# A change to a kernel

A Trainium2 kernel in raw Bass. Each change is traced through the code before it is run; then its result is given, and at the end why.

## The inputs

From the reference program:

~~~python
D_MODEL = 1024
BATCH = 1
SEQ = 512
DEPTH = 1
N_MEM = 256
D_MIX = D_MODEL
D_HYENA = D_MIX // 2
HYENA_GROUPS = 8
HYENA_ORDER = 2
D_MLSTM = D_MIX - D_HYENA
MLSTM_HEADS = 4
MLSTM_HEAD_DIM = D_MLSTM // MLSTM_HEADS
MLSTM_CHUNK = 64
FILTER_BANDS = 16
FILTER_EMB = 1 + 2 * FILTER_BANDS
FILTER_HIDDEN = 64
FILTER_DIRS = 2
FILTER_CH = HYENA_ORDER * FILTER_DIRS * D_HYENA
FILTER_OUT_SCALE = 0.05
DECAY_TARGET = 1e-2
SHORT_DECAY_PCT = 0.3
LONG_DECAY_PCT = 1.5
XATTN_HEADS = 4
XATTN_HEAD_DIM = D_MODEL // XATTN_HEADS
D_FF = 4 * D_MODEL
EPS = 1e-6
HY_COLS = (HYENA_ORDER + 1) * D_HYENA
ML_QK_COLS = 2 * D_MLSTM
ML_GATE_COLS = 4 * MLSTM_HEADS
D_IN_PROJ = HY_COLS + ML_QK_COLS + 2 * D_MLSTM + ML_GATE_COLS
CHUNK = 64
CONV_WIDTH = D_MODEL
CONV_GROUPS = 16
CONV_K = 3
LRU_WIDTH = D_MODEL
LRU_HEADS = 16
LRU_HEAD_DIM = LRU_WIDTH // LRU_HEADS
LRU_CONV_K = 4
LRU_C = 8.0
D_FF_2 = ((-(-8 * D_MODEL // 3)) + 255) // 256 * 256
RMS_EPS = 1e-6
def setup_inputs(seed=0):
    out = dict(first_inputs(seed))
    for name, value in second_inputs(seed + 1).items():
        if name != "x":
            out[name + "_2"] = value
    return out
def setup_inputs(seed=0):
    import zlib
    import numpy as np
    out = dict(_drawn_inputs(seed))
    spreads = {}
    factors = {'hy_filt_freq1': 8.0,
     'hy_filt_freq2': 8.0,
     'hy_norm_g': 4.124,
     'ml_conv_b': 4.245,
     'ml_norm_g': 3.862,
     'norm_x_g': 8.0,
     'norm_mem_g': 8.0,
     'norm_ff_g': 2.793,
     'lru_ba_2': 24.096,
     'lru_bx_2': 8.0,
     'gate_bias_2': 8.0,
     'ln2_g_2': 4.804}
    for name, (base, spread) in spreads.items():
        noise = np.random.default_rng([zlib.crc32(name.encode()), seed]).standard_normal(out[name].shape)
        drawn = base * np.exp(spread * noise) if base else spread * noise
        out[name] = jnp.asarray(drawn.astype(out[name].dtype))
    for name, factor in factors.items():
        out[name] = (out[name] * factor).astype(out[name].dtype)
    return out
~~~

## The kernel

This version passes the check below. Parts that the changes do not touch are left out, as marked.

~~~python
import math
from contextlib import ExitStack
import numpy as np
import concourse.bass as bass
from concourse import mybir
F32 = mybir.dt.float32
F32R = mybir.dt.float32r
ALU = mybir.AluOpType
ACT = mybir.ActivationFunctionType
AX = mybir.AxisListType
P = 128
T = 512
TT = T // P
D = 1024
KT = D // P
MEM = 256
# ... lines 17 to 30 stand in the diff
S_FF = S_XO + N_SQ
S_IN = S_FF + N_FF
S_MG = S_IN + N_IN
S_WO2 = S_MG + N_MG
# ... lines 35 to 44 stand in the diff
E_FF = E_XO + N_SQ
E_IN = E_FF + N_FF
E_MG = E_IN + N_IN
# ... lines 48 to 55 stand in the diff
           ("hy_g", 4), ("ml_g", 4), ("fb1", 1), ("fr1", 1), ("fb2", 1), ("fr2", 1), ("not0", 4))
COL = {}
_n = 0
# ... lines 59 to 68 stand in the diff
    def add(self, ins):
        ins.then_inc(self.sem, 1)
        self.n += 1
    def sync(self):
        self.eng.wait_ge(self.sem, self.off + self.n)
    def loop(self, times, per):
        return _ChainLoop(self, times, per)
class _ChainLoop:
    def __init__(self, chain, times, per):
        self.chain, self.times, self.per = chain, times, per
# ... lines 79 to 91 left out
def build(nc, A, out):
    ctx = ExitStack()
    with ctx:
        def at(name, cols, offset, dt=F32):
            return nc.alloc_sbuf_tensor_at("m_" + name, [P, cols], dt, offset=SBUF0 + offset)
# ... lines 97 to 104 stand in the diff
        YH = at("YH", KT * T, 160 * KB, F32R)
        YL = at("YL", KT * T, 176 * KB, F32R)
# ... lines 107 to 109 left out
        w3 = at("w3", 4 * T, 80 * KB)
        decay = at("decay", TT * T, 88 * KB)
# ... lines 112 to 138 stand in the diff
        K = at("K", KT * MEM, 48 * KB)
        V = at("V", 2 * D, 56 * KB)
        Q = at("Q", KT * T, 136 * KB)
        PR = at("PR", 2 * TT * MEM, 112 * KB)
        PT = at("PT", 2 * T, 120 * KB)
# ... lines 144 to 152 left out
        pA = at("pA", T + 2, 167 * KB)
        t2 = [at(f"t2_{i}", T, (170 + 2 * i) * KB) for i in range(11)]
# ... lines 155 to 169 stand in the diff
            return const[:, bass.ds(k + COL[name], 1)]
        ps = ctx.enter_context(nc.psum_tensor("ps", [P, 8, T], F32))
        def tile(buf, k):
            return buf[:, k * T:(k + 1) * T]
# ... lines 174 to 176 left out
        def dtile(buf, k):
            return buf[:, bass.ds(k * T, T)]
        def f(ap):
            return ap.bitcast(F32)
        landed = [sem(f"landed{i}") for i in range(RING)]
        hi_ready = sem("hi_ready")
        lo_ready = sem("lo_ready")
        pe_done = sem("pe_done")
        evac = sem("evac")
# ... lines 186 to 189 left out
        ld_skip = sem("ld_skip")
        ld_sel = sem("ld_sel")
        ld_mem = sem("ld_mem")
        dchain = sem("dchain")
# ... lines 194 to 204 left out
        norm_rstd = sem("norm_rstd")
# ... lines 206 to 213 stand in the diff
        g_rows = sem("g_rows")
        g_em = sem("g_em")
        g_cols = sem("g_cols")
        g_colsv = sem("g_colsv")
        m_qk = sem("m_qk")
        m_row = sem("m_row")
        m_arg = sem("m_arg")
        m_exp = sem("m_exp")
# ... lines 222 to 229 stand in the diff
        y_back = sem("y_back")
        mixed = sem("mixed")
        z_ready = sem("z_ready")
# ... lines 233 to 260 left out
        sp_exp = sem("sp_exp")
# ... lines 262 to 267 stand in the diff
            def load(n, slot):
                sp.dma_start(raw[:, slot * STRIP:(slot + 1) * STRIP], A["strips"][n]).then_inc(landed[slot], 16)
            for n in range(RING):
                load(n, n)
# ... lines 272 to 284 stand in the diff
                sp.dma_start(out[k], tile(h, k)).then_inc(stored, 16)
            sp.wait_ge(stored, 16 * KT)
        @block.gpsimd
        def _(pool):
            def low(slot):
                c = slice(slot * STRIP, (slot + 1) * STRIP)
                nc.gpsimd.tensor_tensor(w_lo[:, c], raw[:, c], f(w_hi[:, c]), ALU.subtract).then_inc(lo_ready, 1)
            full, rest = divmod(N_STRIPS, RING)
            with pool.Fori(0, full) as i:
                for u in range(RING):
                    pool.wait_ge(hi_ready, i * RING + u + 1)
                    low(u)
            for u in range(rest):
                pool.wait_ge(hi_ready, full * RING + u + 1)
                low(u)
        @block.tensor
        def _(pe):
            def three(dst, slot, k, xh, xl, first, last):
                c = slice(slot * STRIP + k * P, slot * STRIP + (k + 1) * P)
                pe.matmul(dst, w_hi[:, c], xh, start=first, stop=False)
                pe.matmul(dst, w_hi[:, c], xl, start=False, stop=False)
                return pe.matmul(dst, w_lo[:, c], xh, start=False, stop=last)
            def strip(n, slot, bank, xh, xl, kt=KT, taken=None, needs=None, counts=None, width=T):
                pe.wait_ge(lo_ready, n + 1)
                if taken is not None:
                    pe.wait_ge(evac, taken)
                if needs is not None:
                    pe.wait_ge(*needs)
                for k in range(kt):
                    if counts is not None:
                        pe.wait_ge(counts[0], counts[1] + (k + 1))
                    mm = three(ps[:, bank, 0:width], slot, k, xh[:, k * width:(k + 1) * width],
                               xl[:, k * width:(k + 1) * width], k == 0, k == kt - 1)
                mm.then_inc(pe_done, 1)
# ... lines 319 to 331 left out
            for tt in range(TT):
                for u in range(4):
# ... lines 334 to 340 left out
                    for mt in range(2):
                        for k in range(KT):
# ... lines 343 to 347 left out
                            mm = pe.matmul(dst, NL[:, a], w_hi[:, c], start=False, stop=(k == KT - 1))
# ... lines 349 to 353 left out
                for g in range(4):
                    mm = pe.matmul(ps[:, 4 + g, :], hid[0:64, tt * P:(tt + 1) * P],
                                   w3[0:64, g * T:(g + 1) * T], start=True, stop=True)
                mm.then_inc(f_tap, 1)
            pe.wait_ge(evac, E_SPEC)
            pe.wait_ge(f_pair, 2 * TT)
            for s in range(N_SPEC):
                n = S_SPEC + s
                pe.wait_ge(lo_ready, n + 1)
                if s >= 2:
                    pe.wait_ge(evac, E_SPEC + s - 1)
                for part in range(2 if s < 4 else 1):
                    for o in range(2):
                        for k in range(TT):
# ... lines 368 to 444 stand in the diff
                    if q >= 2:
                        pe.wait_ge(mixed, count0 + q - 1)
                    for tt in range(TT):
# ... lines 448 to 460 stand in the diff
                        for part in range(2):
                            for k in range(TT):
                                mm = three(ps[:, (j % 2) * 2 + part, :], n % RING, part * TT + k,
                                           tile(ZH, k), tile(ZL, k), k == 0, k == TT - 1)
                    else:
# ... lines 466 to 470 left out
                        for tt in range(TT):
                            for part in range(2):
                                b = (j % 2) * 2 + part
                                mm = three(ps[:, 4 + tt, :], n % RING, part * TT + tt, tile(QH, b), tile(QL, b),
                                           j == 0 and part == 0, j == 3 and part == 1)
                    mm.then_inc(pe_done, 1)
# ... lines 477 to 528 left out
            with pe.Fori(0, 4) as i:
                for v in range(2):
                    for u in range(6):
# ... lines 532 to 540 left out
                        for g in range(2):
                            mm = three(ps[:, 4 + g, :], s, g, uH[:], uL[:], True, True)
# ... lines 543 to 550 left out
            for size in FFN_CHUNKS:
# ... lines 552 to 556 left out
                with pe.Fori(0, 2) as i:
                    for u in range(4):
                        strip(i * 4 + (s + u), (s + u) % RING, u, FH, FL, kt=size, taken=i * 4 + (e + u - 3),
                              counts=(hidden, 32 + done) if u == 0 else None)
                s, e, done = s + 8, e + 8, done + size
# ... lines 562 to 580 stand in the diff
            def squares(first, times):
                with act.Fori(0, times) as i:
                    for u in range(4):
                        ahead_in(i, 4, first + u)
            act.dma_start(feat[:], A["feat"]).then_inc(ld_filt, 16)
            act.dma_start(const[:], A["const"]).then_inc(ld_filt, 16)
            act.dma_start(memf[:], A["mem"]).then_inc(ld_mem, 16)
            act.dma_start(w3[0:64, :], A["w3"]).then_inc(ld_filt, 16)
            act.dma_start(decay[:], A["decay"]).then_inc(ld_filt, 16)
# ... lines 590 to 599 left out
            for k in range(KT):
                act.dma_start(tile(x_in, k), A["x"][k]).then_inc(ld_x, 16)
            for s in range(N_SPEC):
                ahead(S_SPEC + s)
                act.wait_ge(pe_done, S_SPEC + s + 1)
                for part in range(2 if s < 4 else 1):
                    for o in range(2):
                        dst = HB[:, o * T:(o + 1) * T] if s == 4 else tile((Hc, Hs)[part], o * TT + s)
                        ins = act.activation(dst, ps[:, (s % 2) * 4 + part * 2 + o, :], ACT.Copy)
                        if o == 1 and (part == 1 or s == 4):
                            ins.then_inc(evac, 1)
# ... lines 611 to 652 stand in the diff
            act.wait_ge(mixed, 8)
            act.dma_start(h[:].rearrange("p (k t) -> p k t", k=KT), A["x"].rearrange("k p t -> p k t")
# ... lines 655 to 658 left out
            def exps(hd):
# ... lines 660 to 663 left out
                for tt in range(TT):
                    c = b * TT * MEM + tt * MEM
                    act.activation(PR[:, c:c + MEM], ps[:, b * 6 + tt // 2, (tt % 2) * MEM:(tt % 2 + 1) * MEM],
                                   ACT.Exp, bias=misc[:, b * 16 + 4 + tt:b * 16 + 5 + tt], scale=1.0 / 16,
                                   accum_out=misc[:, b * 16 + 8 + tt:b * 16 + 9 + tt]).then_inc(s_exp, 1)
# ... lines 669 to 725 left out
        def _(dve):
# ... lines 727 to 814 left out
            for tt in range(TT):
                for u in range(4):
                    n = tt * 4 + u
                    dve.wait_ge(pe_done, n + 1)
                    if n < 8:
                        dst, src = K[:, n * MEM:(n + 1) * MEM], ps[:, u, 0:MEM]
                    else:
                        dst = V[:].rearrange("p (a d) -> p a d", a=2)[:, :, (n - 8) * P:(n - 7) * P]
                        src = ps[:, u, 0:MEM].rearrange("p (a d) -> p a d", a=2)
                    dve.tensor_copy(dst, src).then_inc(evac, 1)
# ... lines 825 to 832 left out
            dve.sem_inc(norm_sum, 1)
# ... lines 834 to 862 stand in the diff
                q = slice(32 * d, 32 * d + 4)
                ch.add(dve.tensor_tensor(gF[g, d * T:(d + 1) * T], ps[q, 0, :], rstd[q, :], ALU.mult))
                q = slice(64 + 32 * d, 68 + 32 * d)
                ins = dve.tensor_tensor(gA[g, d * T:(d + 1) * T], ps[q, 0, :], rstd[q, :], ALU.mult)
                if d:
                    ins.then_inc(evac, 1)
                else:
# ... lines 870 to 882 stand in the diff
            def rows(buf, d):
# ... lines 884 to 890 left out
            for d in range(2):
                ch.add(dve.tensor_tensor_scan(rows(gE, d), rows(gA, d), rows(gA, d), 0.0, ALU.max, ALU.max))
            ch.sync()
# ... lines 894 to 975 stand in the diff
                    ch.add(ins)
            ins.then_inc(y_ready, 1)
# ... lines 978 to 994 stand in the diff
                for q, (kind, j) in enumerate(HY_ORDER):
                    if kind == "I":
                        continue
                    dve.wait_ge(pe_done, S_HY + o * N_HY + q + 1)
# ... lines 999 to 1003 left out
                    dve.tensor_tensor(tb, zs, tile(HB, o) if j == 0 else hc, ALU.mult).then_inc(evac, 1)
                    ch.sync()
                    dve.wait_ge(evac, E_HY + o * TT + j + 1)
# ... lines 1007 to 1330 left out
    inv = [[blk(inv_c, j, t) for t in range(TT)] + [blk(inv_s, j, t) for t in range(TT)] for j in range(TT)]
# ... lines 1332 to 1337 left out
    arg = (bands * w).astype(np.float32).astype(np.float64)
# ... lines 1339 to 1343 left out
def kernel(**inputs):
# ... lines 1345 to 1349 left out
    def strips(w, kt=8):
        k, n = w.shape
        s = w.reshape(k // P, P, n // P, P).transpose(2, 1, 0, 3).reshape(n // P, P, k)
        if k < STRIP:
            s = np.concatenate([s, np.zeros((n // P, P, STRIP - k), w.dtype)], axis=2)
        return s
    w_in = x["w_in"]
    gates = np.zeros((D, P), np.float32)
# ... lines 1358 to 1364 stand in the diff
    b_a, c_a, x_a, x_b, g_b, ga, gb = [strips(x["w_in_2"][:, i * D:(i + 1) * D]) for i in range(7)]
# ... lines 1366 to 1376 left out
    at = 0
# ... lines 1378 to 1383 left out
    const = np.zeros((P, NCOL + 4 * P), np.float32)
# ... lines 1385 to 1392 left out
    for i in range(3):
# ... lines 1394 to 1400 stand in the diff
    put("gbb", x["gate_bias_2"][1])
# ... lines 1402 to 1416 left out
    sel = np.zeros((4, 4, P), np.float32)
    for i in range(4):
        sel[i, i] = 1.0
# ... lines 1420 to 1435 left out
~~~

## The check

Each version is built for the chip and then run in the instruction-level simulator with its race detector on. The run must end, and the outputs must be finite and agree with the reference within bounds. A version can fail by a data race, a semaphore race, a deadlock, NaN or inf, wrong values, a read of memory that it has not written, or a refusal by the build. The simulator fills memory that was never written with NaN and refuses most reads of bytes that still belong to an earlier tile. The race detector takes semaphore waits and drains, with what follows from them, as order. Queue order serves between TensorE's matmuls and transposes, except in the row-tile case below; on another engine it does not order a compute instruction's write after an earlier compute instruction's read, whatever the distance. It also counts as data races, when nothing orders them, two engines on one PSUM bank and 32-partition quadrant, reads included; two matmuls from different row tiles of one tiling mode into one bank and quadrant; and two Pool instructions in which different Q7 cores both read or both write the same 16 partitions, the cores being counted from each operand's start partition. A wait on an engine's compute instruction covers its earlier compute instructions. Most reads of SBUF or PSUM bytes last written under another tensor's name are refused, padding included.

## Change 1, to the kernel above

~~~diff
--- before.py
+++ after.py
@@ -17,14 +17,15 @@
 EPS = 1e-6
 RING = 4
 STRIP = 8 * P
-N_SPEC, N_TM, N_QK, N_GATE, N_HY = 5, 20, 8, 1, 8
+N_SPEC, N_VO, N_QK, N_GATE, N_Z, N_HY = 5, 8, 8, 1, 12, 8
 N_KV, N_SQ, N_FF, N_IN, N_MG, N_FFN = 16, 8, 64, 48, 32, 68
 S_KV = 0
 S_SPEC = S_KV + N_KV
-S_TM = S_SPEC + N_SPEC
-S_QK = S_TM + N_TM
+S_VO = S_SPEC + N_SPEC
+S_QK = S_VO + N_VO
 S_GATE = S_QK + N_QK
-S_HY = S_GATE + N_GATE
+S_Z = S_GATE + N_GATE
+S_HY = S_Z + N_Z
 S_WOUT = S_HY + 2 * N_HY
 S_WQ = S_WOUT + N_SQ
 S_XO = S_WQ + N_SQ
@@ -35,10 +36,11 @@
 S_FFN = S_WO2 + N_SQ
 N_STRIPS = S_FFN + N_FFN
 E_SPEC = N_KV
-E_TM = E_SPEC + N_SPEC
-E_QK = E_TM + N_TM
+E_VO = E_SPEC + N_SPEC
+E_QK = E_VO + N_VO
 E_GATE = E_QK + N_QK
-E_HY = E_GATE + N_GATE
+E_Z = E_GATE + N_GATE
+E_HY = E_Z + N_Z
 E_WOUT = E_HY + 8
 E_WQ = E_WOUT + N_SQ
 E_XO = E_WQ + N_SQ
@@ -48,8 +50,11 @@
 E_WO2 = E_MG + N_MG
 E_FFN = E_WO2 + N_SQ
 HY_ORDER = [("F", 0), ("F", 1), ("I", 0), ("F", 2), ("I", 1), ("F", 3), ("I", 2), ("I", 3)]
+STEPS = 4 * 2 * TT
+BLOCKS = N_Z * KT
+BLOCKS_FIRST = 3 * KT
 FFN_CHUNKS = (8, 8, 6)
-COLUMNS = (("mix_g", 8), ("tc0", 20), ("tc1", 20), ("tc2", 20), ("tcb", 20), ("qc0", 8), ("qc1", 8), ("qc2", 8),
+COLUMNS = (("mix_g", 8), ("tc0", 12), ("tc1", 12), ("tc2", 12), ("tcb", 12), ("qc0", 8), ("qc1", 8), ("qc2", 8),
            ("qcb", 8), ("gate_b", 4), ("x_g", 8), ("mem_g", 8), ("ff_g", 8), ("fin_g", 8), ("ln1_g", 8),
            ("ca0", 8), ("ca1", 8), ("ca2", 8), ("cb0", 8), ("cb1", 8), ("cb2", 8), ("cb3", 8), ("cbb", 8),
            ("ba", 8), ("bx", 8), ("lam", 8), ("gba", 8), ("gbb", 8), ("ln2_g", 8), ("fin2_g", 8),
@@ -59,10 +64,14 @@
 for _name, _w in COLUMNS:
     COL[_name] = _n
     _n += _w
-NCOL = 384
+NCOL = 304
 assert _n <= NCOL
 KB = 1024
 SBUF0 = 16512
+def blocks_after(step):
+    return BLOCKS_FIRST + (BLOCKS - BLOCKS_FIRST) * (step + 1) // STEPS
+def first_step(blocks):
+    return next(n for n in range(STEPS) if blocks_after(n) >= blocks)
 class Chain:
     def __init__(self, eng, sem):
         self.eng, self.sem, self.n, self.off = eng, sem, 0, 0
@@ -97,8 +106,8 @@
         def sem(name):
             return ctx.enter_context(nc.semaphore(name))
         raw = at("raw", RING * STRIP, 0)
+        w_lo = at("w_lo", RING * STRIP, 0, F32R)
         w_hi = at("w_hi", RING * STRIP, 16 * KB, F32R)
-        w_lo = at("w_lo", RING * STRIP, 32 * KB, F32R)
         h = at("h", KT * T, 96 * KB)
         XH = at("XH", KT * T, 64 * KB, F32R)
         XL = at("XL", KT * T, 80 * KB, F32R)
@@ -112,27 +121,29 @@
         feat = at("feat", T + 2 * 64, 176 * KB)
         hid = at("hid", T, 179 * KB)
         red = at("red", T, 181 * KB)
-        Hc = at("Hc", 2 * TT * T, 152 * KB)
-        Hs = at("Hs", 2 * TT * T, 168 * KB)
-        HB = at("HB", 2 * T, 184 * KB)
-        TM = at("TM", 20 * T, 96 * KB)
-        QK = at("QK", 8 * T, 136 * KB)
-        cbuf = at("cbuf", 2 * T, 188 * KB)
-        pbuf = at("pbuf", T + 3, 192 * KB + 3584)
-        W = at("W", 8 * T, 64 * KB)
-        gF = at("gF", 2 * T, 80 * KB)
-        gA = at("gA", 2 * T, 84 * KB)
-        gM = at("gM", 2 * T, 88 * KB)
-        gE = at("gE", 2 * T, 92 * KB)
-        gX = at("gX", 2 * T, 64 * KB)
-        gY = at("gY", 2 * T, 68 * KB)
+        Hc = at("Hc", 2 * TT * T, 152 * KB + 128)
+        Hs = at("Hs", 2 * TT * T, 168 * KB + 128)
+        HB = at("HB", 2 * T, 184 * KB + 128)
+        TM = at("TM", 16 * T, 96 * KB)
+        VX = at("VX", 4 * TT * (P + 1), 128 * KB)
+        QK = at("QK", 8 * T, 136 * KB + 128)
+        cbuf = at("cbuf", 2 * T, 188 * KB + 128)
+        czA = at("czA", T, 46 * KB)
+        pbuf = at("pbuf", T + 2, 192 * KB + 5632)
+        W = at("W", 2 * 10 * P, 32 * KB)
+        gM = at("gM", 2 * T, 42 * KB)
+        gF = at("gF", 2 * T, 32 * KB)
+        gA = at("gA", 2 * T, 36 * KB)
+        gE = at("gE", 2 * T, 108 * KB)
+        gX = at("gX", 2 * T, 112 * KB)
+        gY = at("gY", 2 * T, 116 * KB)
         sel = at("sel", 4 * P, 192 * KB + 3584)
-        ZH = at("ZH", TT * T, 136 * KB, F32R)
-        ZL = at("ZL", TT * T, 144 * KB, F32R)
+        ZH = at("ZH", TT * T, 136 * KB + 128, F32R)
+        ZL = at("ZL", TT * T, 144 * KB + 128, F32R)
         QH = at("QH", 4 * T, 120 * KB, F32R)
         QL = at("QL", 4 * T, 128 * KB, F32R)
         skip = at("skip", 2 * T, 192 * KB + 3584)
-        ftmp = at("ftmp", 2 * T, 188 * KB)
+        ftmp = at("ftmp", 2 * T, 188 * KB + 128)
         memf = at("memf", KT * MEM, 152 * KB)
         NH = at("NH", KT * MEM, 160 * KB, F32R)
         NL = at("NL", KT * MEM, 168 * KB, F32R)
@@ -155,15 +166,16 @@
         e0 = at("e0", T, 192 * KB + 3584)
         e1 = at("e1", T, 192 * KB + 5632)
         small = 192 * KB
-        const = at("const", NCOL + 4 * P, small)
+        const = at("const", NCOL + 4 * P, small + 256)
+        sums = at("sums", 16, small + 256 + (NCOL + 4 * P) * 4)
         ident = const[:, NCOL:NCOL + P]
         ones = const[:, NCOL + P:NCOL + 2 * P]
         tri = [const[:, NCOL + 2 * P:NCOL + 3 * P], const[:, NCOL + 3 * P:NCOL + 4 * P]]
-        rstd = at("rstd", T, small + 7680)
-        s0 = at("s0", T, small + 9728)
-        s1 = at("s1", T, small + 11776)
-        acc = at("acc", T, small + 13824)
-        misc = at("misc", 88, small + 15872)
+        rstd = at("rstd", T, small + 7712)
+        s0 = at("s0", T, small + 9760)
+        s1 = at("s1", T, small + 11808)
+        acc = at("acc", T, small + 13856)
+        misc = at("misc", 80, small + 15904)
         def col(name, k=0, rows=P):
             return const[0:rows, COL[name] + k:COL[name] + k + 1]
         def dcol(name, k):
@@ -206,8 +218,11 @@
         x_ready = sem("x_ready")
         conv = sem("conv")
         t_done = sem("t_done")
-        tm_free = sem("tm_free")
+        vo_kept = sem("vo_kept")
         qk_free = sem("qk_free")
+        z_conv = sem("z_conv")
+        z_turned = sem("z_turned")
+        z_kept = sem("z_kept")
         g_abs = sem("g_abs")
         g_exp = sem("g_exp")
         g_ln = sem("g_ln")
@@ -222,8 +237,6 @@
         m_w = sem("m_w")
         m_out = sem("m_out")
         m_outused = sem("m_outused")
-        m_sig = sem("m_sig")
-        m_head = sem("m_head")
         n_inv = sem("n_inv")
         n_root = sem("n_root")
         y_ready = sem("y_ready")
@@ -262,6 +275,12 @@
         def causal(n):
             d, j = n // TT % 2, n % TT
             return slice(0, (j + 1) * P) if d else slice(j * P, T)
+        def weights(n, tt=None):
+            d, j, r = n // TT % 2, n % TT, causal(n)
+            at0 = P * (10 + j * (j + 1) // 2) if d else P * (TT * j - j * (j - 1) // 2)
+            if tt is None:
+                return W[:, at0:at0 + r.stop - r.start]
+            return W[:, at0 + tt * P - r.start:at0 + (tt + 1) * P - r.start]
         block = ctx.enter_context(nc.Block())
         @block.sync
         def _(sp):
@@ -272,13 +291,13 @@
             full, rest = divmod(N_STRIPS - RING, RING)
             with sp.Fori(0, full) as i:
                 for u in range(RING):
-                    sp.wait_ge(lo_ready, i * RING + u + 1)
+                    sp.wait_ge(pe_done, i * RING + u + 1)
                     sp.dma_start(raw[:, u * STRIP:(u + 1) * STRIP],
                                  A["strips"][bass.ds(i * RING + (RING + u), 1)].rearrange("a p c -> (a p) c")
                                  ).then_inc(landed[u], 16)
             for u in range(rest):
                 n = RING + full * RING + u
-                sp.wait_ge(lo_ready, n - RING + 1)
+                sp.wait_ge(pe_done, n - RING + 1)
                 load(n, u)
             for k in range(KT):
                 sp.wait_ge(y_final, k + 1)
@@ -368,77 +387,94 @@
                             mm = three(ps[:, (s % 2) * 4 + part * 2 + o, :], n % RING, part * TT + k,
                                        tap(part, 0, o * TT + k), tap(part, 1, o * TT + k), k == 0, k == TT - 1)
                 mm.then_inc(pe_done, 1)
-            pe.wait_ge(evac, E_TM)
+            pe.wait_ge(evac, E_VO)
             norm(1)
             pe.wait_ge(x_ready, KT)
-            def turn(m, two_before):
-                b = two_before % 2
-                pe.wait_ge(conv, m + 1)
-                pe.wait_ge(tm_free, m + 1)
+            def transposed(bank, b):
                 for tt in range(TT):
-                    mm = pe.transpose(ps[:, 4 + b, tt * P:(tt + 1) * P], cbuf[:, b * T + tt * P:b * T + (tt + 1) * P],
+                    mm = pe.transpose(ps[:, bank, tt * P:(tt + 1) * P], cbuf[:, b * T + tt * P:b * T + (tt + 1) * P],
                                       ident)
-                mm.then_inc(t_done, 1)
-            for u in range(4):
-                strip(S_TM + u, (S_TM + u) % RING, u, XH, XL, taken=E_TM + u - 3)
+                return mm
+            def turn(m):
+                pe.wait_ge(evac, E_VO + m + 1)
+                if m >= 2:
+                    pe.wait_ge(vo_kept, m - 1)
+                transposed(4 + m % 2, m % 2).then_inc(t_done, 1)
+            for u in range(N_VO):
+                strip(S_VO + u, (S_VO + u) % RING, u % 4, XH, XL, taken=E_VO + u - 3)
                 if u:
-                    turn(u - 1, u - 1)
-            with pe.Fori(1, N_TM // 4) as i:
-                for u in range(4):
-                    strip(i * 4 + (S_TM + u), (S_TM + u) % RING, u, XH, XL, taken=i * 4 + (E_TM + u - 3))
-                    turn(i * 4 + (u - 1), u + 1)
-            turn(N_TM - 1, N_TM - 1)
+                    turn(u - 1)
+            turn(N_VO - 1)
             square(S_QK, E_QK, XH, XL, N_QK)
             strip(S_GATE, S_GATE % RING, 0, XH, XL, taken=E_GATE - 3)
+            def z_turn(m):
+                pe.wait_ge(z_conv, m + 1)
+                if m:
+                    pe.wait_ge(z_kept, m)
+                else:
+                    pe.wait_ge(vo_kept, N_VO)
+                transposed(4, 0).then_inc(z_turned, 1)
+            def blocks(first, end):
+                for b in range(first, end):
+                    m, k = divmod(b, KT)
+                    n = S_Z + m
+                    if k == 0:
+                        pe.wait_ge(lo_ready, n + 1)
+                        pe.wait_ge(evac, E_Z + m - 1)
+                    if k == 4 and m:
+                        z_turn(m - 1)
+                    mm = three(ps[:, 2 + m % 2, :], n % RING, k, tile(XH, k), tile(XL, k), k == 0, k == KT - 1)
+                    if k == KT - 1:
+                        mm.then_inc(pe_done, 1)
+            blocks(0, BLOCKS_FIRST)
             pe.wait_ge(g_rows, 1)
-            pe.wait_ge(evac, E_HY)
             for q, src in enumerate((gA, gE)):
                 if q:
                     pe.wait_ge(g_em, 1)
                 for d in range(2):
                     for tt in range(TT):
                         c = q * 32 + (d * TT + tt) * 4
-                        mm = pe.transpose(ps[:, 5, c:c + 4], src[0:4, d * T + tt * P:d * T + (tt + 1) * P],
+                        mm = pe.transpose(ps[:, 7, c:c + 4], src[0:4, d * T + tt * P:d * T + (tt + 1) * P],
                                           ident[0:4, 0:4])
             mm.then_inc(g_cols, 1)
             pe.wait_ge(qk_free, N_QK + 2)
             pe.wait_ge(ld_sel, 16)
-            pe.wait_ge(tm_free, N_TM + 2)
-            def row(n):
-                if n:
-                    pe.wait_ge(m_arg, TT * n)
-                hd, d = divmod(n, 2)
-                pe.matmul(ps[:, 4, :], sel[0:4, hd * P:(hd + 1) * P], gM[0:4, d * T:(d + 1) * T],
+            def row(unit):
+                if unit:
+                    pe.wait_ge(m_arg, TT * unit)
+                hd, d = divmod(unit, 2)
+                pe.matmul(ps[:, 5, :], sel[0:4, hd * P:(hd + 1) * P], gM[0:4, d * T:(d + 1) * T],
                           start=True, stop=True).then_inc(m_row, 1)
+            def outputs(unit):
+                hd, d = divmod(unit, 2)
+                pe.wait_ge(m_w, TT * (unit + 1))
+                if unit:
+                    pe.wait_ge(m_outused, unit)
+                else:
+                    pe.wait_ge(g_colsv, 1)
+                for tt in range(TT):
+                    js = range(tt, TT) if d else range(tt + 1)
+                    for j in js:
+                        v = (hd * TT + j) * (P + 1)
+                        mm = pe.matmul(ps[:, 6 + tt // 2, (tt % 2) * 256:(tt % 2) * 256 + P + 1],
+                                       weights(unit * TT + j, tt), VX[:, v:v + P + 1],
+                                       start=(j == js[0]), stop=(j == js[-1]))
+                mm.then_inc(m_out, 1)
             row(0)
-            for hd in range(4):
-                if hd >= 1:
-                    pe.wait_ge(m_w, 2 * hd)
-                for j in range(TT):
-                    mm = pe.matmul(ps[:, j, :], QK[:, (4 + hd) * T + j * P:(4 + hd) * T + (j + 1) * P], tile(QK, hd),
-                                   start=True, stop=True)
-                mm.then_inc(m_qk, 1)
-                row(2 * hd + 1)
-                for d in range(2):
-                    pe.wait_ge(m_w, 2 * hd + d + 1)
-                    if hd >= 1:
-                        pe.wait_ge(m_outused, 2 * (hd - 1) + d + 1)
-                    elif d == 0:
-                        pe.wait_ge(g_colsv, 1)
-                    for tt in range(TT):
-                        js = range(tt + 1) if d == 0 else range(tt, TT)
-                        for j in js:
-                            wt = W[:, (d * TT + j) * T + tt * P:(d * TT + j) * T + (tt + 1) * P]
-                            pe.matmul(ps[:, 6 + d, tt * P:(tt + 1) * P], wt,
-                                      TM[:, (12 + hd) * T + j * P:(12 + hd) * T + (j + 1) * P],
-                                      start=(j == js[0]), stop=(j == js[-1]))
-                        for j in js:
-                            wt = W[:, (d * TT + j) * T + tt * P:(d * TT + j) * T + (tt + 1) * P]
-                            c = (hd * 2 + d) * TT + tt
-                            mm = pe.matmul(ps[:, 5, c:c + 1], wt, ones[:, 0:1], start=(j == js[0]), stop=(j == js[-1]))
-                    mm.then_inc(m_out, 1)
-                    if d == 0 and hd < 3:
-                        row(2 * hd + 2)
+            pe.wait_ge(evac, E_Z)
+            for n in range(STEPS):
+                hd, j, r = n // (2 * TT), n % TT, causal(n)
+                if n >= 2:
+                    pe.wait_ge(m_w, n - 1)
+                pe.matmul(ps[:, n % 2, r], QK[:, (4 + hd) * T + j * P:(4 + hd) * T + (j + 1) * P],
+                          QK[:, hd * T + r.start:hd * T + r.stop], start=True, stop=True).then_inc(m_qk, 1)
+                if n % TT == TT - 1 and n < STEPS - 1:
+                    row(n // TT + 1)
+                blocks(BLOCKS_FIRST if n == 0 else blocks_after(n - 1), blocks_after(n))
+                if n % TT == 0 and n:
+                    outputs(n // TT - 1)
+            z_turn(N_Z - 1)
+            outputs(7)
             def back(first, tiles, count0):
                 for q in range(4):
                     b = 6 + q % 2
@@ -448,13 +484,17 @@
                         c = (first + q) * T + tt * P
                         mm = pe.transpose(ps[:, b, tt * P:(tt + 1) * P], TM[:, c:c + P], ident)
                     mm.then_inc(y_back, 1)
-            pe.wait_ge(y_ready, 1)
-            back(16, 4, 0)
             for o in range(2):
                 pe.wait_ge(z_ready, TT * (o + 1))
+                if o == 0:
+                    pe.wait_ge(m_w, STEPS)
+                    pe.wait_ge(evac, E_HY)
                 for q, (kind, j) in enumerate(HY_ORDER):
                     n = S_HY + o * N_HY + q
                     pe.wait_ge(lo_ready, n + 1)
+                    if o == 0 and q == 2:
+                        pe.wait_ge(y_ready, 1)
+                        back(12, 4, 0)
                     if kind == "F":
                         if o or j >= 2:
                             pe.wait_ge(evac, E_HY + o * TT + j - 1)
@@ -562,19 +602,17 @@
             norm(6)
         @block.scalar
         def _(act):
-            def high(n, slot, count, after=None):
+            def high(n, slot, count):
                 act.wait_ge(landed[slot], count * 16)
-                if after is not None:
-                    act.wait_ge(pe_done, after)
                 c = slice(slot * STRIP, (slot + 1) * STRIP)
                 act.activation(w_hi[:, c], raw[:, c], ACT.Copy).then_inc(hi_ready, 1)
             def ahead(n):
                 m = n + 3
                 if m < N_STRIPS:
-                    high(m, m % RING, m // RING + 1, m - 3 if m >= RING else None)
+                    high(m, m % RING, m // RING + 1)
             def ahead_in(turn, per, n):
                 m = n + 3
-                high(None, m % RING, turn * (per // RING) + (m // RING + 1), turn * per + (m - 3))
+                high(None, m % RING, turn * (per // RING) + (m // RING + 1))
             def root(n, dst=rstd):
                 act.wait_ge(norm_inv, n + 1)
                 act.activation(dst[:], s0[:], ACT.Sqrt).then_inc(norm_rstd, 1)
@@ -611,42 +649,59 @@
                         else:
                             ins.then_inc(achain, 1)
             root(1)
-            act.sem_inc(tm_free, 2)
             act.sem_inc(qk_free, 2)
-            with act.Fori(0, N_TM // 4) as i:
-                for u in range(4):
-                    ahead_in(i, 4, S_TM + u)
-                    act.wait_ge(t_done, i * 4 + (u + 1))
-                    act.wait_ge(norm_rstd, 2)
-                    act.activation(dtile(TM, i * 4 + u), ps[:, 4 + u % 2, :], ACT.Copy).then_inc(tm_free, 1)
+            act.dma_start(sel[0:4, :], A["sel"]).then_inc(ld_sel, 16)
+            for u in range(N_VO):
+                ahead(S_VO + u)
+                act.wait_ge(t_done, u + 1)
+                if u < 4:
+                    vx = VX[:, u * TT * (P + 1):(u + 1) * TT * (P + 1)].rearrange("p (a c) -> p a c", a=TT)[:, :, 0:P]
+                    act.activation(vx, ps[:, 4 + u % 2, :].rearrange("p (a c) -> p a c", a=TT), ACT.Copy
+                                   ).then_inc(vo_kept, 1)
+                else:
+                    act.activation(tile(TM, 8 + u), ps[:, 4 + u % 2, :], ACT.Sigmoid).then_inc(vo_kept, 1)
             with act.Fori(0, N_QK // 4) as i:
                 for u in range(4):
                     ahead_in(i, 4, S_QK + u)
-                    act.wait_ge(conv, i * 4 + (N_TM + u + 1))
+                    act.wait_ge(conv, i * 4 + (u + 1))
                     act.wait_ge(norm_rstd, 2)
                     act.activation(dtile(QK, i * 4 + u), cbuf[:, (u % 2) * T:(u % 2 + 1) * T], ACT.Silu
                                    ).then_inc(qk_free, 1)
             act.wait_ge(qk_free, N_QK + 2)
             ahead(S_GATE)
+            ahead(S_Z)
             act.wait_ge(g_abs, 1)
-            act.dma_start(sel[0:4, :], A["sel"]).then_inc(ld_sel, 16)
-            act.wait_ge(tm_free, N_TM + 2)
-            for hd in range(4):
-                act.activation(tile(TM, 16 + hd), tile(TM, 16 + hd), ACT.Sigmoid).then_inc(m_sig, 1)
             act.activation(gX[0:4, :], gX[0:4, :], ACT.Exp, scale=-1.0).then_inc(g_exp, 1)
             act.wait_ge(g_exp, 1)
             act.activation(gX[0:4, :], gX[0:4, :], ACT.Ln, bias=1.0).then_inc(g_ln, 1)
             act.wait_ge(g_rows, 1)
             act.activation(gE[0:4, :], gE[0:4, :], ACT.Exp, scale=-1.0).then_inc(g_em, 1)
-            for n in range(4 * 2 * TT):
+            def keep(m):
+                act.wait_ge(z_turned, m + 1)
+                act.activation(tile(TM, m), ps[:, 4, :], ACT.Copy).then_inc(z_kept, 1)
+            ahead(S_Z + 1)
+            keep(0)
+            ahead(S_Z + 2)
+            keep(1)
+            act.wait_ge(g_cols, 1)
+            for n in range(STEPS):
                 act.wait_ge(m_arg, n + 1)
                 e = (s0, s1)[n % 2][:, causal(n)]
                 act.activation(e, e, ACT.Exp).then_inc(m_exp, 1)
+                for m in range(2, N_Z):
+                    if m > 2 and first_step(m * KT + 1) == n - 1:
+                        ahead(S_Z + m)
+                    if m < N_Z - 1 and first_step(m * KT + 13) == n - 1:
+                        keep(m)
+            keep(N_Z - 1)
+            act.wait_ge(z_conv, N_Z)
+            act.wait_ge(m_row, 8)
+            act.dma_start(skip[:], A["skip"]).then_inc(ld_skip, 16)
+            ahead(S_HY)
+            ahead(S_HY + 1)
             act.wait_ge(n_inv, 1)
             act.activation(misc[:, 0:16], misc[:, 16:32], ACT.Sqrt).then_inc(n_root, 1)
-            act.wait_ge(m_out, 8)
-            act.dma_start(skip[:], A["skip"]).then_inc(ld_skip, 16)
-            for q in range(2 * N_HY):
+            for q in range(2, 2 * N_HY):
                 ahead(S_HY + q)
             act.wait_ge(n_inv, 2)
             act.activation(misc[:, 0:32], misc[:, 32:64], ACT.Sqrt).then_inc(n_root, 1)
@@ -834,29 +889,48 @@
             for k in range(KT):
                 split(tile(XH, k), tile(XL, k), tile(x_in, k), col("mix_g", k), x_ready)
             norm(1)
-            dve.wait_ge(pe_done, S_TM)
+            dve.wait_ge(pe_done, S_VO)
             ch.add(dve.memset(pbuf[:], 0.0))
-            ch.sync()
-            def convolved(first_s, first_e, first_m, tiles, cols, slot_free):
-                with ch.loop(tiles // 4, 8) as i:
-                    for u in range(4):
-                        m = i * 4 + u
-                        dve.wait_ge(pe_done, i * 4 + (first_s + u + 1))
-                        dve.tensor_tensor(pbuf[:, 1:T + 1], ps[:, u, :], rstd[:], ALU.mult).then_inc(evac, 1)
-                        dve.wait_ge(evac, i * 4 + (first_e + u + 1))
-                        ch.add(dve.tensor_scalar(s0[:], pbuf[:, 1:T + 1], dcol(cols + "1", m), dcol(cols + "b", m),
-                                                 ALU.mult, ALU.add))
-                        ch.sync()
-                        ch.add(dve.scalar_tensor_tensor(s1[:], pbuf[:, 0:T], dcol(cols + "0", m), s0[:],
-                                                        ALU.mult, ALU.add))
-                        ch.sync()
-                        dve.wait_ge(slot_free, i * 4 + (u + 1))
-                        dve.scalar_tensor_tensor(cbuf[:, (u % 2) * T:(u % 2 + 1) * T], pbuf[:, 2:T + 2],
-                                                 dcol(cols + "2", m), s1[:], ALU.mult, ALU.add).then_inc(conv, 1)
-                        dve.wait_ge(conv, i * 4 + (first_m + u + 1))
-            convolved(S_TM, E_TM, 0, N_TM, "tc", tm_free)
-            dve.wait_ge(tm_free, N_TM + 2)
-            convolved(S_QK, E_QK, N_TM, N_QK, "qc", qk_free)
+            ch.add(dve.memset(VX[:].rearrange("p (a c) -> p a c", c=P + 1)[:, :, P:P + 1], 1.0))
+            ch.sync()
+            for u in range(N_VO):
+                dve.wait_ge(pe_done, S_VO + u + 1)
+                if u >= 2:
+                    dve.wait_ge(t_done, u - 1)
+                dve.tensor_tensor(cbuf[:, (u % 2) * T:(u % 2 + 1) * T], ps[:, u % 4, :], rstd[:], ALU.mult
+                                  ).then_inc(evac, 1)
+            dve.wait_ge(t_done, N_VO)
+            with ch.loop(N_QK // 4, 8) as i:
+                for u in range(4):
+                    m = i * 4 + u
+                    dve.wait_ge(pe_done, i * 4 + (S_QK + u + 1))
+                    dve.tensor_tensor(pbuf[:, 1:T + 1], ps[:, u, :], rstd[:], ALU.mult).then_inc(evac, 1)
+                    dve.wait_ge(evac, i * 4 + (E_QK + u + 1))
+                    ch.add(dve.tensor_scalar(s0[:], pbuf[:, 1:T + 1], dcol("qc1", m), dcol("qcb", m),
+                                             ALU.mult, ALU.add))
+                    ch.sync()
+                    ch.add(dve.scalar_tensor_tensor(s1[:], pbuf[:, 0:T], dcol("qc0", m), s0[:], ALU.mult, ALU.add))
+                    ch.sync()
+                    dve.wait_ge(qk_free, i * 4 + (u + 1))
+                    dve.scalar_tensor_tensor(cbuf[:, (u % 2) * T:(u % 2 + 1) * T], pbuf[:, 2:T + 2],
+                                             dcol("qc2", m), s1[:], ALU.mult, ALU.add).then_inc(conv, 1)
+                    dve.wait_ge(conv, i * 4 + (u + 1))
+            dve.wait_ge(qk_free, N_QK + 2)
+            def z_convolved(m):
+                dve.wait_ge(pe_done, S_Z + m + 1)
+                if m:
+                    dve.wait_ge(z_conv, m)
+                dve.tensor_tensor(pbuf[:, 1:T + 1], ps[:, 2 + m % 2, :], rstd[:], ALU.mult).then_inc(evac, 1)
+                dve.wait_ge(evac, E_Z + m + 1)
+                ch.add(dve.tensor_scalar(czA[:], pbuf[:, 1:T + 1], col("tc1", m), col("tcb", m), ALU.mult, ALU.add))
+                ch.sync()
+                ch.add(dve.scalar_tensor_tensor(cbuf[:, T:2 * T], pbuf[:, 0:T], col("tc0", m), czA[:],
+                                                ALU.mult, ALU.add))
+                ch.sync()
+                if m:
+                    dve.wait_ge(z_turned, m)
+                dve.scalar_tensor_tensor(cbuf[:, 0:T], pbuf[:, 2:T + 2], col("tc2", m), cbuf[:, T:2 * T],
+                                         ALU.mult, ALU.add).then_inc(z_conv, 1)
             g = slice(0, 4)
             dve.wait_ge(pe_done, S_GATE + 1)
             for d in range(2):
@@ -870,13 +944,14 @@
                     ch.add(ins)
             ch.add(dve.memset(gM[:], 0.0))
             ch.sync()
-            dve.wait_ge(evac, E_HY)
+            dve.wait_ge(evac, E_Z)
             for d in range(2):
                 for buf, k in ((gF, d), (gA, 2 + d)):
                     x = buf[g, d * T:(d + 1) * T]
                     ch.add(dve.tensor_scalar(x, x, col("gate_b", k, 4), None, ALU.add))
             ch.sync()
             dve.scalar_tensor_tensor(gX[g, :], gF[g, :], -1.0, gF[g, :], ALU.mult, ALU.max).then_inc(g_abs, 1)
+            z_convolved(0)
             dve.wait_ge(g_ln, 1)
             ch.add(dve.scalar_tensor_tensor(gY[g, :], gF[g, :], 0.0, gX[g, :], ALU.min, ALU.subtract))
             ch.sync()
@@ -894,82 +969,98 @@
             ch.add(dve.tensor_scalar(gM[g, :], gE[g, :], -1.0, None, ALU.mult))
             ch.sync()
             dve.tensor_tensor(gE[g, :], gE[g, :], gF[g, :], ALU.add).then_inc(g_rows, 1)
+            z_convolved(1)
+            z_convolved(2)
             dve.wait_ge(g_cols, 1)
-            dve.tensor_copy(misc[:, 0:64], ps[:, 5, 0:64]).then_inc(g_colsv, 1)
+            dve.tensor_copy(misc[:, 0:64], ps[:, 7, 0:64]).then_inc(g_colsv, 1)
             dve.wait_ge(g_colsv, 1)
             def arg(n):
                 hd, d, j = n // (2 * TT), n // TT % 2, n % TT
                 dve.wait_ge(m_row, n // TT + 1)
                 c = (d * TT + j) * 4 + hd
-                dve.tensor_scalar((s0, s1)[n % 2][:, causal(n)], ps[:, 4, causal(n)], misc[:, c:c + 1], 0.0,
+                dve.tensor_scalar((s0, s1)[n % 2][:, causal(n)], ps[:, 5, causal(n)], misc[:, c:c + 1], 0.0,
                                   ALU.add, ALU.min).then_inc(m_arg, 1)
             def weigh(n):
-                hd, d, j = n // (2 * TT), n // TT % 2, n % TT
+                unit, d, j = n // TT, n // TT % 2, n % TT
                 e = (s0, s1)[n % 2]
                 dve.wait_ge(m_exp, n + 1)
                 c = slice(j * P, (j + 1) * P)
                 ch.add(dve.tensor_tensor(e[:, c], e[:, c], tri[d], ALU.mult))
                 ch.sync()
-                dve.wait_ge(m_qk, hd + 1)
-                if hd:
-                    dve.wait_ge(m_out, 2 * (hd - 1) + d + 1)
-                r = causal(n)
-                ins = dve.scalar_tensor_tensor(W[:, (d * TT + j) * T + r.start:(d * TT + j) * T + r.stop],
-                                               ps[:, j, r], float(P) ** -0.5, e[:, r], ALU.mult, ALU.mult)
-                if j == TT - 1:
-                    ins.then_inc(m_w, 1)
-                    dve.wait_ge(m_w, n // TT + 1)
-                else:
-                    ch.add(ins)
-                    ch.sync()
-            def outputs(hd):
-                dve.wait_ge(m_out, 2 * hd + 2)
-                den, inv = misc[:, 64:72], misc[:, 72:80]
-                ch.add(dve.tensor_copy(den, ps[:, 5, hd * 8:hd * 8 + 8]))
+                dve.wait_ge(m_qk, n + 1)
+                if unit >= 2:
+                    dve.wait_ge(m_out, unit - 1)
+                dve.scalar_tensor_tensor(weights(n), ps[:, n % 2, causal(n)], float(P) ** -0.5, e[:, causal(n)],
+                                         ALU.mult, ALU.mult).then_inc(m_w, 1)
+            def outputs(unit):
+                hd, d = divmod(unit, 2)
+                dve.wait_ge(m_out, unit + 1)
+                num = ps[:, 6:8, :].rearrange("p a (b c) -> p (a b) c", b=2)
+                den, inv = misc[:, 64:68], misc[:, 72:76]
+                raw_den = num[:, :, P:P + 1].rearrange("p a c -> p (a c)")
+                ch.sync()
+                ch.add(dve.tensor_copy(den, raw_den))
                 ch.sync()
                 ch.add(dve.scalar_tensor_tensor(den, den, -1.0, den, ALU.mult, ALU.max))
                 ch.sync()
-                ch.add(dve.tensor_tensor(den, den, misc[:, 32 + hd:64:4], ALU.max))
+                ch.add(dve.tensor_tensor(den, den, misc[:, 32 + d * 16 + hd:48 + d * 16:4], ALU.max))
                 ch.sync()
                 ch.add(dve.reciprocal(inv, den))
                 ch.sync()
-                for d in range(2):
-                    for tt in range(TT):
-                        c = slice(tt * P, (tt + 1) * P)
-                        r = misc[:, 72 + d * TT + tt:73 + d * TT + tt]
-                        if d == 0:
-                            ins = dve.tensor_scalar(acc[:, c], ps[:, 6, c], r, None, ALU.mult)
-                        else:
-                            ins = dve.scalar_tensor_tensor(acc[:, c], ps[:, 7, c], r, acc[:, c], ALU.mult, ALU.add)
-                        if tt < TT - 1:
-                            ch.add(ins)
-                    ins.then_inc(m_outused, 1)
-                    ch.sync()
-                    dve.wait_ge(m_outused, 2 * hd + d + 1)
-                dve.wait_ge(m_sig, hd + 1)
-                o = tile(TM, 16 + hd)
+                for tt in range(TT):
+                    c = slice(tt * P, (tt + 1) * P)
+                    r = misc[:, 72 + tt:73 + tt]
+                    if d == 0:
+                        ins = dve.tensor_scalar(acc[:, c], num[:, tt, 0:P], r, None, ALU.mult)
+                    else:
+                        ins = dve.scalar_tensor_tensor(acc[:, c], num[:, tt, 0:P], r, acc[:, c], ALU.mult, ALU.add)
+                    if tt < TT - 1:
+                        ch.add(ins)
+                ins.then_inc(m_outused, 1)
+                ch.sync()
+                dve.wait_ge(m_outused, unit + 1)
+                if d == 0:
+                    return
+                dve.wait_ge(vo_kept, 4 + hd + 1)
+                o = tile(TM, 12 + hd)
                 ch.add(dve.tensor_tensor(o, o, acc[:], ALU.mult))
                 ch.sync()
-                ch.add(dve.tensor_tensor(rstd[:], o, o, ALU.mult))
-                ch.sync()
-                ch.add(dve.tensor_reduce(gF[:, hd * TT:(hd + 1) * TT], rstd[:].rearrange("p (a c) -> p a c", a=TT),
+                ch.add(dve.tensor_tensor(acc[:], o, o, ALU.mult))
+                ch.sync()
+                ch.add(dve.tensor_reduce(sums[:, hd * TT:(hd + 1) * TT], acc[:].rearrange("p (a c) -> p a c", a=TT),
                                          AX.X, ALU.add))
-            for n in range(4 * 2 * TT):
-                if n == 0:
-                    arg(0)
-                if n + 1 < 4 * 2 * TT:
+            arg(0)
+            for n in range(STEPS):
+                if n + 1 < STEPS:
+                    if n:
+                        dve.wait_ge(m_w, n)
                     arg(n + 1)
                 weigh(n)
-                if n % (2 * TT) == TT - 1 and n > 2 * TT:
-                    outputs(n // (2 * TT) - 1)
-            outputs(3)
-            ch.sync()
-            ch.add(dve.tensor_scalar(misc[:, 16:32], gF[:, 0:16], 1.0 / P, EPS, ALU.mult, ALU.add))
+                if n % TT == 1 and n > TT:
+                    outputs(n // TT - 1)
+                for m in range(3, N_Z):
+                    if min(first_step((m + 1) * KT) + 1, STEPS - 1) == n:
+                        z_convolved(m)
+            def tview(first, tt):
+                return TM[:, first * T:(first + 4) * T].rearrange("p (j t c) -> p j t c", j=4, t=TT)[:, :, tt, :]
+            def v3(ap):
+                return ap.rearrange("p (j c) -> p j c", c=P)
+            def z_pair(tt):
+                ch.add(dve.tensor_copy(v3(tile(ZH, tt)), tview(0, tt)))
+                ch.sync()
+                dve.tensor_tensor(v3(tile(ZL, tt)), tview(0, tt), v3(f(tile(ZH, tt))), ALU.subtract
+                                  ).then_inc(z_ready, 1)
+            dve.wait_ge(z_kept, 4)
+            for tt in range(TT):
+                z_pair(tt)
+            outputs(7)
+            ch.sync()
+            ch.add(dve.tensor_scalar(misc[:, 16:32], sums[:], 1.0 / P, EPS, ALU.mult, ALU.add))
             ch.sync()
             dve.reciprocal(misc[:, 16:32], misc[:, 16:32]).then_inc(n_inv, 1)
             dve.wait_ge(n_root, 1)
             for hd in range(4):
-                o = tile(TM, 16 + hd).rearrange("p (a c) -> p a c", a=TT)
+                o = tile(TM, 12 + hd).rearrange("p (a c) -> p a c", a=TT)
                 r = misc[:, hd * TT:(hd + 1) * TT].rearrange("p (a c) -> p a c", c=1).to_broadcast([P, TT, P])
                 ins = dve.tensor_tensor(o, o, r, ALU.mult)
                 if hd < 3:
@@ -978,17 +1069,7 @@
             for q in range(4):
                 dve.wait_ge(y_back, q + 1)
                 split(tile(XH, 4 + q), tile(XL, 4 + q), ps[:, 6 + q % 2, :], col("ml_g", q), mixed)
-            def tview(first, tt):
-                return TM[:, first * T:(first + 4) * T].rearrange("p (j t c) -> p j t c", j=4, t=TT)[:, :, tt, :]
-            def v3(ap):
-                return ap.rearrange("p (j c) -> p j c", c=P)
-            def z_pair(tt):
-                ch.add(dve.tensor_copy(v3(tile(ZH, tt)), tview(0, tt)))
-                ch.sync()
-                dve.tensor_tensor(v3(tile(ZL, tt)), tview(0, tt), v3(f(tile(ZH, tt))), ALU.subtract
-                                  ).then_inc(z_ready, 1)
-            for tt in range(TT):
-                z_pair(tt)
+            dve.wait_ge(z_kept, N_Z)
             ta, tb = ftmp[:, 0:T], ftmp[:, T:2 * T]
             dve.wait_ge(ld_skip, 16)
             for o in range(2):
@@ -1358,7 +1439,7 @@
     for at, g in ((0, 1), (32, 3), (64, 0), (96, 2)):
         gates[:, at:at + 4] = w_in[:, 3584 + 4 * g:3584 + 4 * g + 4]
     parts = [strips(x["xa_wk"]), strips(x["xa_wv"]), spec,
-             strips(w_in[:, 0:1536]), strips(w_in[:, 2560:3584]), strips(w_in[:, 1536:2560]), strips(gates),
+             strips(w_in[:, 2560:3584]), strips(w_in[:, 1536:2560]), strips(gates), strips(w_in[:, 0:1536]),
              order, order, strips(x["w_out"]), strips(x["xa_wq"]), strips(x["xa_wo"])]
     for c in range(4):
         parts += [strips(x["ff_w1"][:, c * D:(c + 1) * D]), strips(x["ff_w2"][c * D:(c + 1) * D])]
@@ -1394,7 +1475,6 @@
         put(f"tc{i}", x["hy_conv_w"][i])
         put(f"qc{i}", x["ml_conv_w"][i])
         put(f"ca{i}", x["conv_a_w_2"][i])
-    const[:, COL["tc1"] + 12:COL["tc1"] + 20] = 1.0
     for i in range(4):
         put(f"cb{i}", x["conv_b_w_2"][i])
     put("gba", x["gate_bias_2"][0])
~~~

### Trace

1. Hunks, in order.
- Constants: N_TM=20 becomes N_VO=8 plus N_Z=12, with z strips after the gate; "tc" columns go 20 to 12, NCOL 384 to 304; `blocks_after` and `first_step` added.
- SBUF: `w_lo` moves onto `raw` (offset 0). 32-48 KB takes W, gF, gA, gM, czA. TM has 16 tiles, VX is new, gE/gX/gY go inside TM. QK, Hc, Hs, HB, cbuf, ZH, ZL, ftmp shift by 128 B. const, sums, rstd, s0, s1, acc, misc are repacked.
- Semaphores: vo_kept, z_conv, z_turned, z_kept added; tm_free, m_sig, m_head dropped. `weights()` added.
- SP: reload waits on pe_done instead of lo_ready.
- PE: VO turns in banks 4/5, z blocks in 2/3, z turns in 4, rows in 5, scores in 0/1, outputs in 6/7, gate columns in 7; `back` moves to q==2.
- ACT: `high` loses its pe_done wait; new interleaving. DVE: same, with sums and per-unit outputs. Host: strip order.

2. Counts. Old 20+8+1=29, new 8+8+1+12=29, so S_HY=50 and S_WOUT stay. S_VO=21, S_QK=29, S_GATE=37, S_Z=38. Printed columns add to 268, within 304. Host order v/o, qk, gates, z matches. Closes.

3. Does `w_lo` on `raw` lose data? ACT reads raw and signals hi_ready; Pool waits for it, then subtracts element by element in place; PE reads w_lo after lo_ready. SP reloads slot u after `pe_done >= n-RING+1`, which follows the last w_lo and w_hi read. ACT's `landed` wait then implies that pe_done, so dropping `after` loses no order. Each slot has its own landed semaphore, one load in flight. Reads of raw follow a DMA under raw, and reads of w_lo follow Pool. Closes.

4. SBUF bytes. W is 2*10*128*4=10240: 32-42 KB; gM 42-46; czA 46-48. VX is 4*4*129*4=8256: 128 KB to 136 KB+64, below QK at 136 KB+128. QK ends at 152 KB+128=Hc; Hc, Hs, HB, cbuf abut to 192 KB+128; const at +256 ends at +3520, sums at +3584, sel at +5632, pbuf (2056) at +7688, rstd from +7712. misc ends at +16224: 16512+196608+16224=229344, within 229376. Fits.

5. Aliases. gF/gA lie under W. weigh(0) follows the g_cols wait; PE's transposes follow g_rows, whose instruction is gF's last read, and g_cols covers the gA reads. gE/gX/gY are TM tiles 6-11; ACT writes only tiles 0 and 1 before `act.wait_ge(g_cols, 1)`, and its g_rows wait covers gX and gY. Closes.

6. VO. cbuf write u>=2 waits t_done u-1; turn(m) waits E_VO+m+1, the very increment of the cbuf write. Banks 4/5: turn(m) waits vo_kept m-1. u=0..3 fills VX columns 0:128 of each 129 and DVE's memset fills column 128, both before PE reads. u=4..7 fills TM 12-15 with the sigmoid. What lay at 128 KB earlier (taps) is in left-out lines; the memset follows pe_done S_VO and norm(1).

7. QK. conv now starts at 0 on both engines; qk_free starts at 2, so write m=2 waits 3, the first Silu. The loop adds 2*4=8 per trip, as declared.

8. z before the steps. Strip 0 waits E_Z-1, strip 1 E_Z, strip 2 E_Z+1 (z0 evacuated, same bank 2). z_turn(0) sits at block 12 and waits z_conv 1; DVE's z_convolved(0) precedes `wait_ge(g_ln, 1)` and needs only block 7. z_turn(1) at block 20 needs z_conv 2, after g_rows, and z_kept 1, after g_em; ACT has already given exp and ln. Strips S_Z+2 and S_Z+3 come from ahead(S_GATE) and ahead(S_Z), both before g_abs is waited. No cycle.

9. Steps, deadlock question. blocks_after(n)=24+floor(2.25(n+1)): 26 at n=0, 60 at n=15, 96 at n=31. z_convolved(3): first_step(32)=3, DVE iteration 4; z_turn(3) is block 36, first_step(37)=5. DVE iteration 4 needs score 4 and arg(5), issued before PE step 5's blocks. In general, the turn is five blocks after the strip and a step adds at most three, so the turn is at least one step later than the strip's end; score and row of that step precede its blocks. PE outputs(k-1) at step 4k precede DVE outputs at 4k+1.

10. ACT in the steps. keep(2): first_step(29)=2, iteration 3. It follows exp(3), which needs arg(3) from DVE iteration 2, issued before any later z work. ahead(S_Z+11): first_step(89)=28, iteration 29; keep(10): first_step(93)=30, iteration 31. Every m from 2 to 10 is kept once and keep(11) comes after the loop. DVE z_convolved(11) is clamped to iteration 31, needs block 95 and z_turned 11; z_turn(11) follows. No cycle.

11. Scores and weights. Score n>=2 waits m_w n-1, so weigh(n-2) has left its bank. arg(n+1) waits m_w n before overwriting s. Row(1) at n=3 waits m_arg 4, and DVE issued arg(3) in iteration 2; arg(4) then has m_row 2. W offsets forward 0,4,7,9 and backward 10,11,13,16 blocks, total 20. `weights(n, tt)` stays inside each range. unit>=2 waits m_out unit-1, freeing the half used two units before.

12. Outputs. Groups at columns 0 and 256 of a bank run one after the other; the Trainium skill's PSUM page says a first matmul clears the bank's bits, not data, so a finished group survives. Each group is 129 wide, inside 256. PE waits m_outused unit, and g_colsv for bank 7 at unit 0. Denominators use misc columns 32+(d*4+tt)*4+hd, matching the transpose order. The opening ch.sync orders acc reuse; rstd is no longer overwritten, which z needs. A DVE read over banks 6 and 7 is allowed by the Trainium skill's advanced-details page. Closes.

13. Hyena. ZH lies on QK: weigh(31) waited m_qk 32. QH lies on TM 12-15 and QL on VX: DVE waits y_back 1 to 4 before its hyena loop, and m_out 8 in outputs(7). F0/F1 use banks 0-3 after m_w 32 and E_HY. ahead(S_HY+1) needs F0 only, which does not wait on n_root, so placing it before the n_inv wait is safe; y_ready then releases `back`. skip waits z_conv 12 and m_row 8 before covering pbuf and sel. ftmp on cbuf follows z_kept 12. XH tiles 4-7 are overwritten after y_back, after all z blocks. I0's wait is in left-out lines.

14. Nothing printed fails. The riskiest access is the in-place `w_lo` over `raw`, closed by `sp.wait_ge(pe_done, i * RING + u + 1)`; next is the step interleaving, closed by the five-block distance. Residual risk is in early tenants of 128 KB and hidden readers of removed names. Forecast: it passes.

Verdict before the run: it passes the check (chance of passing: 80 in 100).

### Result

The version passed the check.

## Why change 1 passed

A near version failed with a data race:

~~~text
RaceCondition: Single-core race (core 0)
READ(m_VX_70) without proper synchronization with prior op WRITE(m_ZH_83) which is DVE instruction #443, but this READ is only synchronized with DVE instructions through #442.
Prior Instruction I-6652 : DVE TensorCopy wait:S[z_kept]>=4 out=[dt.float32r@m_ZH_83_set:[[2048, 128], [1, 512]]] in=[dt.float32@m_TM_69_set:[[8192, 128], [512, 4], [1, 128]]]  update:S[dchain]++1
[cut]
~~~

From that version to this one:

~~~diff
--- before.py
+++ after.py
@@ -139,6 +139,6 @@
         gY = at("gY", 2 * T, 116 * KB)
         sel = at("sel", 4 * P, 192 * KB + 3584)
-        ZH = at("ZH", TT * T, 136 * KB, F32R)
-        ZL = at("ZL", TT * T, 144 * KB, F32R)
+        ZH = at("ZH", TT * T, 136 * KB + 128, F32R)
+        ZL = at("ZL", TT * T, 144 * KB + 128, F32R)
         QH = at("QH", 4 * T, 120 * KB, F32R)
         QL = at("QL", 4 * T, 128 * KB, F32R)
~~~

The weakest place is the end of `VX`. It holds 4*4*129 floats, 8256 bytes, so it runs from 128 KB to 136 KB + 64. DVE writes `ZH` in `z_pair`, which stands before DVE's `outputs(7)` and waits only for `z_kept` 4. PE's `outputs(7)`, still reading the head-3 part of `VX`, waits for `m_w` 32, for `m_outused` 7 and, through `z_turn(N_Z - 1)`, for `z_conv` 12. All three increments precede `z_pair`.

The line that keeps this right is `ZH = at("ZH", TT * T, 136 * KB + 128, F32R)`: no byte is shared, so no order is needed. At `136 * KB` the first 64 bytes of `ZH` are the last 16 floats of `VX`: 15 values and the column of ones for head 3, j=3. The message names this: `READ(m_VX_70)` against a DVE TensorCopy into `m_ZH_83` with `wait:S[z_kept]>=4`, the first copy of `z_pair(0)`. The reader is likely a PE matmul of `outputs(7)`; its id is not printed. #442 is likely the last instruction of `z_convolved(11)`.

The rule, from the check and the message, is that a read and a write of shared bytes on two engines need a wait or a drain, with what follows from it, between them; here the write would have to wait for the last read, which `m_out` 8 marks. `ZL` moved too, to stay clear of the shifted `ZH`.

On a chip. No chip run of this version is shown, and a pass in the simulator leaves that open.

The trace in hindsight. The forecast was right. Steps 4 and 13 decided it: step 4 put the end of `VX` at 136 KB+64 and `QK` at 136 KB+128, and step 13 put `ZH` on `QK`. Neither said that `z_pair` runs unordered with PE's last `VX` reads, so the gap of 64 bytes was not named as the protection.

Step 5 is false in "ACT writes only tiles 0 and 1 before `act.wait_ge(g_cols, 1)`": ACT also wrote tiles 12-15 in the VO loop, as step 6 says. Tiles 6-11 stay free, so its closing holds.

Steps 5 and 6 rested partly on left-out lines; the pass settles for the simulator the doubts about early tenants of 128 KB and hidden uses of removed names.

To carry over. When a buffer gains padding columns and outgrows a round size, compare its new end in bytes with every buffer placed at the old boundary, and for any overlap find the wait that orders the last read before the new write.
